# A change to a kernel

A Trainium2 kernel in raw Bass. Each change is traced through the code before it is run; then its result is given, and at the end why.

## The inputs

From the reference program:

~~~python
D_MODEL = 1024
BATCH = 1
SEQ = 512
DEPTH = 2
DEC_BATCH = 8
DEC_SEQ = 8
PAST_LEN = 2048
PAGE_SIZE = 128
N_A_LAYERS = DEPTH // 2
N_B_LAYERS = DEPTH - N_A_LAYERS
A_EXPAND = 128
A_HEADS = D_MODEL // A_EXPAND
A_DK = A_EXPAND
A_DV = D_MODEL // A_HEADS
A_CHUNK = 64
B_HEADS = 16
B_HEAD_DIM = D_MODEL // B_HEADS
Q_BLOCK = 128
D_FF = ((8 * D_MODEL // 3 + 255) // 256) * 256
RMS_EPS = 1e-6
MASK_VALUE = -1e30
MIN_F = 1e-30
kernel_name = 'hgrn2_fox_yoco_step'
F32 = jnp.float32
_drawn_inputs = setup_inputs
def setup_inputs(seed: int = 0) -> dict:
    key = jax.random.key(seed)
    ks = jax.random.split(key, 24)
    n_pages = PAST_LEN // PAGE_SIZE
    n_used = DEC_BATCH * n_pages
    n_pool = (5 * n_used + 3) // 4
    res = (2 * DEPTH) ** -0.5
    sd = D_MODEL ** -0.5
    def nrm(k, shape, s):
        return s * jax.random.normal(k, shape, F32)
    def gain(k, shape):
        return 1.0 + 0.05 * jax.random.normal(k, shape, F32)
    page_table = jax.random.permutation(ks[6], n_pool)[:n_used].reshape(DEC_BATCH, n_pages).astype(jnp.int32)
    return {
        'x_prompt': nrm(ks[0], (BATCH, SEQ, D_MODEL), 1.0),
        'x_sample': nrm(ks[1], (DEC_BATCH, DEC_SEQ, D_MODEL), 1.0),
        'state_hgrn': nrm(ks[2], (N_A_LAYERS, DEC_BATCH, A_HEADS, A_DK, A_DV), 0.5),
        'cache_k': nrm(ks[3], (n_pool, PAGE_SIZE, B_HEADS, B_HEAD_DIM), 1.0),
        'cache_v': nrm(ks[4], (n_pool, PAGE_SIZE, B_HEADS, B_HEAD_DIM), 1.0),
        'cache_logf': jax.nn.log_sigmoid(3.0 + jax.random.normal(ks[5], (n_pool, PAGE_SIZE, B_HEADS), F32)),
        'page_table': page_table,
        'a_norm': gain(ks[7], (N_A_LAYERS, D_MODEL)),
        'a_w_in': nrm(ks[8], (N_A_LAYERS, D_MODEL, 2 * A_HEADS * A_DK + 2 * A_HEADS * A_DV), sd),
        'a_lb': nrm(ks[9], (N_A_LAYERS, A_HEADS * A_DK), 0.5),
        'a_onorm': gain(ks[10], (N_A_LAYERS, A_DV)),
        'a_w_out': nrm(ks[11], (N_A_LAYERS, A_HEADS * A_DV, D_MODEL), sd * res),
        'kv_norm': gain(ks[12], (D_MODEL,)),
        'w_kvf': nrm(ks[13], (D_MODEL, 2 * B_HEADS * B_HEAD_DIM + B_HEADS), sd),
        'b_f': 3.0 + nrm(ks[14], (B_HEADS,), 0.1),
        'k_norm': gain(ks[15], (B_HEAD_DIM,)),
        'b_norm': gain(ks[16], (N_B_LAYERS, D_MODEL)),
        'b_wq': nrm(ks[17], (N_B_LAYERS, D_MODEL, B_HEADS * B_HEAD_DIM), sd),
        'q_norm': gain(ks[18], (N_B_LAYERS, B_HEAD_DIM)),
        'b_wo': nrm(ks[19], (N_B_LAYERS, B_HEADS * B_HEAD_DIM, D_MODEL), sd * res),
        'ffn_norm': gain(ks[20], (DEPTH, D_MODEL)),
        'w_gate_up': nrm(ks[21], (DEPTH, D_MODEL, 2 * D_FF), sd),
        'w_down': nrm(ks[22], (DEPTH, D_FF, D_MODEL), (D_FF ** -0.5) * res),
    }
def setup_inputs(seed=0):
    import zlib
    import numpy as np
    out = dict(_drawn_inputs(seed))
    spreads = {}
    factors = {'cache_logf': 2.934, 'a_onorm': 3.198, 'b_norm': 8.0, 'q_norm': 8.0}
    for name, (base, spread) in spreads.items():
        noise = np.random.default_rng([zlib.crc32(name.encode()), seed]).standard_normal(out[name].shape)
        drawn = base * np.exp(spread * noise) if base else spread * noise
        out[name] = __import__('jax').numpy.asarray(drawn.astype(out[name].dtype))
    for name, factor in factors.items():
        out[name] = (out[name] * factor).astype(out[name].dtype)
    return out
~~~

## The kernel

This version passes the check below. Parts that the changes do not touch are left out, as marked.

~~~python
from contextlib import ExitStack
import numpy as np
import concourse.bass as bass
from concourse import mybir
F32 = mybir.dt.float32
F32R = mybir.dt.float32r
I32 = mybir.dt.int32
ACT = mybir.ActivationFunctionType
ALU = mybir.AluOpType
AX = mybir.AxisListType
P = 128
D = 1024
KD = D // P
SEQ = 512
NB, NQ = 8, 8
# ... lines 16 to 19 left out
BH, DH = 16, 64
FF = 2816
KF = FF // P
PAGES, PAGE = 16, 128
PAST = PAGES * PAGE
# ... lines 25 to 35 left out
def shape_constants():
# ... lines 37 to 39 left out
    c = {
# ... lines 41 to 43 left out
        "c_headmean": (i[:, None] // DH == i[None, :] // DH) / DH,
# ... lines 45 to 52 left out
        "c_rowhead": np.tile(np.repeat(i[:, None] // NQ % 2 == np.arange(2)[None, :], DH, axis=1), (1, 2)),
# ... lines 54 to 62 left out
class Core:
# ... lines 64 to 67 left out
    def page(self, sp, b, p):
        at = b * PAGES + p
# ... lines 70 to 217 left out
def hgrn_layer(k, gain, next_weights):
    nc, ps = k.nc, k.ps
# ... lines 220 to 230 left out
    with ExitStack() as st:
# ... lines 232 to 261 left out
        with nc.Block() as block:
# ... lines 263 to 304 left out
            def _(pe):
# ... lines 306 to 321 left out
                def tile(out, a, b):
                    return pe.matmul(out, a, b, start=True, stop=True, skip_group_check=True)
                def scores(h):
                    kk, qq = keys[:, h % 2], q[:, h % 2]
                    pe.wait_ge(e["decayed"], h + 1)
                    pe.wait_ge(e["evicted"], UNITS * h + V + 1)
                    if h > 0:
                        if turns[h] == 6:
                            pe.wait_ge(e["logged"], h)
                        else:
                            pe.wait_ge(first.raw, 4)
                        pe.wait_ge(e["keyrows"], h)
                        pe.wait_ge(e["squared"], h)
                    for c in range(4):
                        pe.transpose(ps[:, turns[h], c * P:(c + 1) * P], v[:, c * P:(c + 1) * P], k.ident[:])
                        pe.transpose(ps[:, turns[h] + 1, c * P:(c + 1) * P], kd[:, c * P:(c + 1) * P], k.ident[:])
                    pe.transpose(ps[0:NS, 4, 384:512], v[:, SEQ:T], k.ident[:])
                    pe.transpose(ps[0:NS, 3, 384:512], kd[:, SEQ:T], k.ident[:]).then_inc(e["turned"], 1)
                    pe.wait_ge(e["even"], h + 1)
                    if h > 0:
                        pe.wait_ge(e["attended"], h)
                        pe.wait_ge(e["placed"], h)
                    for a in range(4):
                        for l in range(DIAG + 1):
                            for c in range(4):
                                cols = slice(a * P + 32 * c, a * P + 32 * (c + 1))
                                left, right = (kk, qq) if l == DIAG else (x[l], x[l])
                                at = a % 2 * 192 + l * 32
                                tile(ps[rows(c), 2 + a // 2, at:at + 32], left[:, cols], right[:, cols])
                        for c in (0, 2):
                            s = a * P + 32 * c
                            tile(ps[rows(c), 4, a * 96:a * 96 + 32], x[5][:, s:s + 32], x[5][:, s + 32:s + 64])
                        for c in (0, 1):
                            s = a * P + 32 * c
                            tile(ps[rows(c), 4, a * 96 + 32:a * 96 + 96], x[6][:, s:s + 32], x[6][:, a * P + 64:(a + 1) * P])
                    for l in range(SLEVELS + 1):
                        for c in range(2):
                            cols = slice(SEQ + 32 * c, SEQ + 32 * (c + 1))
                            left, right = (kk, qq) if l == SLEVELS else (x[l], x[l])
                            mm = tile(ps[rows(c), 2, 384 + l * 32:384 + (l + 1) * 32], left[:, cols], right[:, cols])
                    mm.then_inc(e["scored"], 1)
# ... lines 363 to 372 left out
                def outputs(h):
# ... lines 374 to 382 left out
                    for b in range(NB):
                        for r in (slice(0, 64), slice(64, P)):
                            mm = pe.matmul(ps[r, 5, b * NQ:(b + 1) * NQ], s0[:, b, r], qd[:, h % 2, SEQ + b * NQ:SEQ + (b + 1) * NQ],
                                           start=False, stop=True, skip_group_check=True)
# ... lines 387 to 404 left out
                for p in range(H):
# ... lines 406 to 409 left out
                    if p >= 1:
                        scores(p - 1)
# ... lines 412 to 420 left out
                scores(H - 1)
# ... lines 422 to 561 left out
            def _(dve):
                STEPS = LEVELS + 1
                def lower_bound():
                    dve.wait_ge(first.late, 16 * len(k.late_loads))
                    dve.tensor_scalar(k.qn8[:], k.qn[:], DH ** -0.5, None, ALU.mult)
# ... lines 567 to 702 left out
class PastDecay:
    TURN, SUM, SPILL, FETCH, STORE, NEW, STORE_NEW, SHIFT = 7, 9, 3, 5, 14, 11, 14, 17
    PAGES_AT = 20
    def __init__(self, k, pages, shift):
        self.k, self.pages, self.shift = k, pages, shift
        self.shifted, self.spilled = (k.sem("pd_" + n) for n in ("shifted", "spilled"))
        self.pages_loaded, self.gather, self.newloaded = (k.sem("pd_" + n) for n in ("pages", "gathered", "newloaded"))
# ... lines 710 to 712 left out
    def load_pages(self, sp):
        k = self.k
        sp.dma_start(self.pages[:], k.w["page_table"].rearrange("b p -> (b p)").unsqueeze(1)).then_inc(self.pages_loaded, 16)
    def fetch(self, pool):
        pool.wait_ge(self.pages_loaded, 16)
        pool.indirect_dma_start(self.gathered, None, self.k.w["cache_logf"].rearrange("n t h -> n (t h)"),
                                bass.IndirectOffsetOnAxis(ap=self.pages[:, 0:1], axis=0)).then_inc(self.gather, 16)
    def room(self, st, x_at):
# ... lines 721 to 725 left out
        self.off, self.lnew = k.sb(st, "pd_off", [P, PAGES + 1]), k.sb(st, "pd_lnew", [P, NQ])
# ... lines 727 to 747 left out
    def load_shift(self, sp):
        sp.wait_ge(self.newstored, 32)
        for c in range(4):
            for a in range(2):
                at = a * DH + c * 2 * NQ
# ... lines 753 to 822 left out
    def pool_new(self, pool):
# ... lines 824 to 834 left out
        pool.wait_ge(self.offset, PAGES + 1)
        pool.tensor_scalar(self.cnew[:, 0, :], tile[:, at], self.off[:, PAGES:PAGES + 1], None, ALU.subtract).then_inc(self.cum, 1)
# ... lines 837 to 843 left out
class Pages:
# ... lines 845 to 847 left out
    def __init__(self, k):
# ... lines 849 to 852 left out
        self.order, n = [], 0
        while len(self.order) < 2 * NB * PAGES:
            if n < NB * PAGES:
                self.order += [("k", n), ("k", n + 1)] if n % 2 == 0 else []
            self.order += [("v", m) for m in self.mixed_at(n)]
            n += 1
        self.index = {page: l for l, page in enumerate(self.order)}
    def mixed_at(self, n):
        last, lag = NB * PAGES, self.LAG
        if n < last:
            return [n - lag] if n >= lag else []
        return [m for m in (last - lag + 2 * (n - last), last - lag + 2 * (n - last) + 1) if m < last]
    def add(self, homes):
        self.homes += homes
    def home(self, which, m):
        return self.homes[self.index[which, m] % self.HOMES]
    def done(self, which, m):
        l = self.index[which, m]
        return self.loaded[l % self.HOMES], (l // self.HOMES + 1) * 16
    def load(self, sp, l, number=None):
        which, m = self.order[l]
        if number is None:
            number = self.number(sp, l)
        sp.dma_start(self.homes[l % self.HOMES], self.caches[which][bass.ds(number, 1)].rearrange("o t n -> t (o n)")
                     ).then_inc(self.loaded[l % self.HOMES], 16)
    def number(self, sp, l):
        _, m = self.order[l]
        return self.k.page(sp, m // PAGES, m % PAGES)
def attention(k, kf, qf, vrows, oT, past, pages, row_stored, room):
    nc, ps = k.nc, k.ps
    e = {n: k.sem("at_" + n) for n in (
        "const", "fixed", "selected", "filled", "scored", "saved", "mx", "max", "exp", "sum", "inv", "queries", "tailed",
        "vnew", "mixed", "om", "rload", "newrows", "selloaded", "headed")}
    u = {n: k.sem("pa_" + n) for n in (
        "const", "rounded", "ones", "qhigh", "khigh", "qlow", "klow", "rows", "scored", "max", "exp", "inv", "scaled", "mixed", "done")}
    copied = {n: k.sem("at_copied_" + n) for n in ("act", "dve")}
    nextw = {n: k.sem("at_next_" + n) for n in ("loaded", "high", "low")}
    G, C, J = 4, 4, KD
    KSTEPS, LAST = NB * PAGES, NB * PAGES + 11
    RING, KSLOTS = 3, 4
    MIX_BANK, UNIT_BANK, OUT_BANK = 5, 6, 7
    TILE, VW = 2 * 2 * NQ, 2 * P
    U, PR, PT = 8, 3, 2
    FIRST_UNIT, PAIR_STEPS = 20, 15
    TURN_LAG, MIX_LAG, OUT_LAG = 2, 4, 11
    def exp_step(c, half):
        return PAGES * (c + 1) + (2 + half if c < NB - 1 else 1)
    def prob_step(c, half):
        return PAGES * (c + 1) + (5 if c < NB - 1 else 2) + half
    mixed_last = {m // PAGES: n for n in range(LAST) for m in pages.mixed_at(n) if m % PAGES == PAGES - 1}
    def out_step(c):
        return mixed_last[c] + 1
    def unit_at(n, lag):
        j, i = divmod(n - lag - FIRST_UNIT, PAIR_STEPS)
        return U * j + i if 0 <= j < KD and i < U else None
    def mix_at(n):
        w = unit_at(n, MIX_LAG)
        return w // 2 if w is not None and w % 2 == 0 else None
    ring, ordinal = {}, {"act": {}, "dve": {}}
    def enter(entry, engine):
        ring[entry] = len(ring)
        ordinal[engine][ring[entry]] = len(ordinal[engine])
    for n in range(LAST + 2):
        if n < KSTEPS:
            enter(("key", n, 0), "act")
            enter(("key", n, 1), "dve")
# ... lines 919 to 926 stand in the diff
                    enter(("prob", c, 2 * half), "act")
                    enter(("prob", c, 2 * half + 1), "dve")
            if n == prob_step(c, 1):
                enter(("new", c), "dve")
# ... lines 931 to 936 stand in the diff
    def ring_bank(n):
        return ps[:, 2 + n % RING, :]
    def tile(c):
        return slice(TILE * c, TILE * (c + 1))
    at = [k.pages_at]
    def put(name, shape, dt=F32):
        size = 4
        for d in shape[1:]:
            size *= d
        first, at[0] = at[0], at[0] + (size + 31) // 32 * 32
        return nc.alloc_sbuf_tensor_at("at_" + name, shape, dt, offset=first)
    qa, ka = (put(n, [P, 2, SEQ], F32R) for n in ("qa", "ka"))
    qb, kb = (put(n, [DH + 4, 2, SEQ], F32R) for n in ("qb", "kb"))
    upr, upt = put("upr", [P, PR, SEQ]), put("upt", [P, PT, SEQ])
    assert at[0] >= k.pages_at + 4 * (2 * KF * P + D)
    causal_r, ident_r = put("causal_r", [P, P], F32R), put("ident_r", [P, P], F32R)
    unm, utot, uinv = (put(n, [P, U]) for n in ("unm", "utot", "uinv"))
    causal = upr[:, 0, 0:P]
    kt, pr, pp = put("kt", [P, KSLOTS, SEQ]), put("pr", [P, 2, PAST]), put("pp", [P, PAGES, P])
    qp = put("qp", [P, 2, J, TILE])
    rowr, sel, rowsel = put("rowr", [P, 2, SEQ], F32R), put("sel", [P, G, P]), put("rowsel", [P, G, P], F32R)
    rowl, rown = put("rowl", [2 * BH, P], F32R), put("rown", [2 * BH, NB, NQ], F32R)
    scausal, pickq, rowhead = put("scausal", [P, NQ]), put("pickq", [P, 2 * C * NQ]), put("rowhead", [P, VW])
    mx, tot, nm, total, inv = (put(n, [P, w]) for n, w in (("mx", G + 1), ("tot", 3), ("nm", 1), ("total", 1), ("inv", 2)))
    stail, ptail, om = put("stail", [P, NQ]), put("ptail", [P, NQ]), put("om", [P, VW])
    far = put("pages", [P, 2, D])
    assert at[0] <= nc.sbuf_top, (at[0], nc.sbuf_top)
    vn, ptt, headrow = room[0:NQ, 0:D], room[0:NQ, D:D + P], room[0:2 * BH, D + P:D + 2 * P]
    pages.add([far[:, 0, :], far[:, 1, :], vrows[:, 4, :]])
    assert len(pages.homes) == pages.HOMES
    sample = lambda flat: flat.rearrange("p (j n) -> p j n", j=KD)[:, :, SEQ:T]
    ks, qs = sample(kf), sample(qf)
    def packed(b, r):
        t = qp[DH * r:DH * (r + 1), b % 2]
        return bass.AP(t.tensor, t.offset + r * NQ, [list(t.ap[0]), [C * TILE + 2 * NQ, 2], [TILE, C], [1, NQ]])
    def query(b, r):
        return qs[DH * r:DH * (r + 1), :, b * NQ:(b + 1) * NQ].rearrange("p (a j) n -> p a j n", a=2)
    def pairs(rows, c):
        return rows.rearrange("p (a c n) -> p c a n", a=2, c=C)[:, c]
    def unit(w):
# ... lines 977 to 979 left out
    with nc.Block() as block:
        @block.sync
        def _(sp):
            AHEAD = pages.HOMES // 2 + 2
            def page(l):
                number = pages.number(sp, l)
                if l >= pages.HOMES:
                    which, m = pages.order[l - pages.HOMES]
# ... lines 988 to 991 left out
                elif l == pages.HOMES - 1:
                    sp.wait_ge(row_stored, 128)
                pages.load(sp, l, number)
            def row(b):
                if b >= 2:
                    sp.wait_ge(e["scored"], PAGES * (b - 1))
                sp.dma_start(rowr[:, b % 2, :].bitcast(F32), k.neg_decay[b * BH:(b + 1) * BH].rearrange("h s (g n) -> (h s g) n", g=4)
                             ).then_inc(e["rload"], 16)
            def new_values(c):
                if c >= 1:
                    sp.wait_ge(e["mixed"], c * PAGES)
                sp.dma_start(vn, k.out["v_sample"][c].rearrange("q h d -> q (h d)")).then_inc(e["vnew"], 16)
            def unit_rows(j):
# ... lines 1005 to 1008 left out
                sp.dma_start(qb[DH + 2:DH + 4].bitcast(F32), k.cum_prompt[0:2, 2 * j:2 * j + 2]).then_inc(u["rows"], 16)
                sp.dma_start(kb[DH:DH + 2].bitcast(F32), k.cum_prompt[2:4, 2 * j:2 * j + 2]).then_inc(u["rows"], 16)
# ... lines 1011 to 1013 left out
            for l in range(pages.EARLY, pages.EARLY + 2):
# ... lines 1015 to 1017 left out
            for l in range(pages.EARLY + 2, pages.EARLY + 6):
# ... lines 1019 to 1025 left out
            for l in range(pages.EARLY + 6, pages.HOMES):
# ... lines 1027 to 1030 left out
            l = pages.HOMES
            for n in range(LAST + AHEAD):
                if n % PAGES == AHEAD + 1 and 2 <= n // PAGES + 1 < NB:
                    row(n // PAGES + 1)
# ... lines 1035 to 1039 left out
                while l < len(pages.order) and (l < pages.index["k", n // 2 * 2] if n < KSTEPS else True):
                    page(l)
                    l += 1
                    if n >= KSTEPS and pages.order[l - 1][1] % 2 == 1:
# ... lines 1044 to 1046 left out
        def _(pe):
# ... lines 1048 to 1050 left out
            def key(n, f):
                q, a = divmod(n, 2)
                if a == 0 and f == 0:
                    for p in range(2):
                        pe.wait_ge(*pages.done("k", 2 * q + p))
                x = ring["key", n, f]
                reuse(x)
                for i in range(2):
                    j = C * a + 2 * f + i
                    for p in range(2):
                        mm = pe.transpose(ring_bank(x)[:, (2 * i + p) * P:(2 * i + p + 1) * P],
                                          pages.home("k", 2 * q + p)[:, j * P:(j + 1) * P], k.ident[:])
                mm.then_inc(e["filled"], 1)
            def scores(n):
                b, group, a, half = n // PAGES, n // 4, n % 2, n // 2 % 2
                if n % 4 == 0 and group >= 2:
                    pe.wait_ge(e["saved"], group - 1)
                if n % PAGES == 0:
                    pe.wait_ge(e["queries"], 2 * b + 2)
                wait_copied(pe, ring["key", n, 0])
                wait_copied(pe, ring["key", n, 1])
                for c in range(C):
                    mm = pe.matmul(ps[tile(c), group % 2, half * 2 * P:(half + 1) * 2 * P], qp[:, b % 2, C * a + c, :],
                                   kt[:, (2 * n + c // 2) % KSLOTS, c % 2 * 2 * P:(c % 2 + 1) * 2 * P],
                                   start=n % 4 == 0, stop=False, skip_group_check=True)
                if n % 4 == 3:
                    if n % PAGES == 3:
                        pe.wait_ge(e["rload"], 16 * b + 16)
                        pe.wait_ge(e["selected"], 1)
                    mm = pe.matmul(ps[:, group % 2, :], rowsel[:, group % G, :], rowr[:, b % 2, :], start=False, stop=True,
                                   skip_group_check=True)
                mm.then_inc(e["scored"], 1)
            def tail(b):
                n = ring["tail", b]
                bank = ring_bank(n)
                reuse(n)
                if b == 0:
                    pe.wait_ge(e["const"], 48)
                    pe.wait_ge(e["newrows"], 32)
                    pe.wait_ge(e["fixed"], 2)
                pe.matmul(bank[:, 0:NQ], rowl[:], rown[:, b, :], start=True, stop=False, skip_group_check=True)
                pe.matmul(bank[:, 0:NQ], k.ident[:], scausal[:], start=False, stop=False, skip_group_check=True)
                for a in range(2):
                    for c in range(C):
                        mm = pe.matmul(bank[tile(c), 0:NQ], qp[:, b % 2, C * a + c, :], ks[:, C * a + c, b * NQ:(b + 1) * NQ],
                                       start=False, stop=a == 1, skip_group_check=True)
                mm.then_inc(e["filled"], 1)
# ... lines 1098 to 1108 left out
            def mix(m):
                c, p = divmod(m, PAGES)
                pe.wait_ge(*pages.done("v", m))
                if p == 0 and c > 0:
                    pe.wait_ge(e["om"], c)
                if p % 4 == 0:
                    wait_copied(pe, ring["prob", c, p // 4])
                rows = pages.home("v", m)
                for t in range(C):
                    out = ps[tile(t), MIX_BANK, 0:VW].rearrange("p (a n) -> p a n", a=2)
                    mm = pe.matmul(out, pp[:, p, tile(t)], pairs(rows, t), start=p == 0, stop=False, skip_group_check=True)
                if p == PAGES - 1:
                    wait_copied(pe, ring["new", c])
                    pe.wait_ge(e["vnew"], (c + 1) * 16)
                    for t in range(C):
                        out = ps[tile(t), MIX_BANK, 0:VW].rearrange("p (a n) -> p a n", a=2)
                        mm = pe.matmul(out, ptt[:, tile(t)], pairs(vn, t), start=False, stop=True, skip_group_check=True)
                mm.then_inc(e["mixed"], 1)
            def pick(c):
                n = ring["pick", c]
                pe.wait_ge(e["om"], c + 1)
                reuse(n)
                for a in range(2):
                    mm = pe.matmul(ring_bank(n)[:, a * C * NQ:(a + 1) * C * NQ], om[:, a * P:(a + 1) * P],
                                   pickq[:, a * C * NQ:(a + 1) * C * NQ], start=True, stop=True)
                mm.then_inc(e["filled"], 1)
            def unit_score(w):
                j, a, i = unit(w)
                n = width(w)
                if w == 0:
                    pe.wait_ge(u["rounded"], 2)
                if w % U == 0:
                    pe.wait_ge(u["rows"], 32 * j + 32)
                    pe.wait_ge(u["qhigh"], 4 * j + 4)
                    pe.wait_ge(u["khigh"], 4 * j + 4)
                    pe.wait_ge(u["qlow"], 2 * j + 2)
                    pe.wait_ge(u["klow"], 2 * j + 2)
                if w > 0:
                    pe.wait_ge(u["exp"], w)
                out = ps[:, UNIT_BANK, 0:n]
                pe.matmul(out, qa[:, a, i * P:(i + 1) * P], ka[:, a, 0:n], start=True, stop=False)
                pe.matmul(ps[:, UNIT_BANK, i * P:n], ident_r[:], causal_r[:], start=False, stop=False)
                pe.matmul(out, qb[:, a, i * P:(i + 1) * P], kb[:, a, 0:n], start=False, stop=True).then_inc(u["scored"], 1)
            def unit_turn(w):
                n = ring["unit", w]
                pe.wait_ge(u["scaled"], w + 1)
                reuse(n)
                for c in range(width(w) // P):
                    mm = pe.transpose(ring_bank(n)[:, c * P:(c + 1) * P], upr[:, w % PR, c * P:(c + 1) * P], k.ident[:])
                mm.then_inc(e["filled"], 1)
            def unit_mix(t):
                j, _, i = unit(2 * t)
                if i == 0 and j > 0:
                    pe.wait_ge(u["done"], j)
# ... lines 1163 to 1185 stand in the diff
                            probabilities(c, 2 * half)
# ... lines 1187 to 1199 stand in the diff
                x = ring["key", n, 0]
                act.wait_ge(e["filled"], x + 1)
                if n >= 2:
                    act.wait_ge(e["scored"], n - 1)
                act.activation(kt[:, 2 * n % KSLOTS, :], ring_bank(x), ACT.Copy).then_inc(copied["act"], 1)
            def save(group):
                b, g = divmod(group, G)
                act.wait_ge(e["scored"], 4 * group + 4)
                if b >= 2:
                    act.wait_ge(e["filled"], ring["prob", b - 2, g] + 1)
                act.activation(pr[:, b % 2, g * SEQ:(g + 1) * SEQ], ps[:, group % 2, :], ACT.Identity, bias=past.shift[:, b:b + 1]
                               ).then_inc(e["saved"], 1)
            def exponentials(c, half):
                if half == 0:
                    act.wait_ge(e["max"], c + 1)
                    if c > 0:
                        act.wait_ge(e["sum"], c)
                        act.wait_ge(e["filled"], ring["new", c - 1] + 1)
                    act.activation(ptail[:], stail[:], ACT.Exp, bias=nm[:, 0:1], accum_out=tot[:, 2:3]).then_inc(e["exp"], 1)
                rows = pr[:, c % 2, half * D:(half + 1) * D]
                act.activation(rows, rows, ACT.Exp, bias=nm[:, 0:1], accum_out=tot[:, half:half + 1]).then_inc(e["exp"], 1)
            def probability(c, g):
                n = ring["prob", c, g]
                act.wait_ge(e["filled"], n + 1)
                if c > 0:
                    act.wait_ge(e["mixed"], (c - 1) * PAGES + 4 * g + 4)
                act.activation(pp[:, 4 * g:4 * g + 4, :], ring_bank(n).rearrange("p (a n) -> p a n", a=4), ACT.Copy
                               ).then_inc(copied["act"], 1)
            def query_high(j):
                if j == 0:
                    act.wait_ge(row_stored, 128)
                else:
                    act.wait_ge(u["scored"], U * j)
                for a in range(2):
                    own = slice(DH * a, DH * (a + 1))
                    for out in (qa[own, a, :], qb[0:DH, a, :]):
                        act.activation(out, qf[own, j * T:j * T + SEQ], ACT.Copy).then_inc(u["qhigh"], 1)
            def unit_exponential(w):
                n = width(w)
                act.wait_ge(u["max"], w + 1)
                if w >= PR:
                    act.wait_ge(e["filled"], ring["unit", w - PR] + 1)
                if w >= U:
                    act.wait_ge(u["inv"], w - U + 1)
                act.activation(upr[:, w % PR, 0:n], ps[:, UNIT_BANK, 0:n], ACT.Exp, bias=unm[:, w % U:w % U + 1],
                               accum_out=utot[:, w % U:w % U + 1]).then_inc(u["exp"], 1)
            def unit_copy(w):
                n, x = width(w), ring["unit", w]
                act.wait_ge(e["filled"], x + 1)
                if w >= PT:
                    act.wait_ge(u["mixed"], (w - PT) // 2 + 1)
                act.activation(upt[:, 0, 0:n], ring_bank(x)[:, 0:n], ACT.Copy).then_inc(copied["act"], 1)
            def output(j):
                act.wait_ge(u["mixed"], 4 * j + 4)
                act.activation(oT[:, j * T:j * T + SEQ], ps[:, OUT_BANK, :], ACT.Copy).then_inc(u["done"], 1)
            act.wait_ge(past.shifted, 128)
            for n in range(LAST + 2):
                if n < KSTEPS:
                    key(n)
                if n == 0:
                    act.wait_ge(e["selloaded"], 16)
                    act.activation(rowsel[:], sel[:], ACT.Copy).then_inc(e["selected"], 1)
# ... lines 1262 to 1269 stand in the diff
                            exponentials(c, half)
                w = unit_at(n, 1)
                if w is not None:
                    unit_exponential(w)
                w = unit_at(n, TURN_LAG)
                if w is not None and w % 2 == 0:
                    unit_copy(w)
                for c in range(NB):
                    for half in range(2):
                        if n == prob_step(c, half):
                            probability(c, 2 * half)
                j, i = divmod(n - FIRST_UNIT, PAIR_STEPS)
                if i == OUT_LAG and 0 <= j < KD:
                    output(j)
                if n == FIRST_UNIT - 8:
                    query_high(0)
                    act.wait_ge(u["const"], 16)
                    act.activation(causal_r[:], causal, ACT.Copy).then_inc(u["rounded"], 1)
# ... lines 1288 to 1293 stand in the diff
        @block.gpsimd
        def _(pool):
            raw, high, low = (r[:, 0:KD, :] for r in k.ring)
            pool.wait_ge(row_stored, 128)
            for rows in (qb, kb):
                pool.memset(rows[DH:DH + 4].bitcast(F32), 1.0).then_inc(u["ones"], 1)
            for j in range(KD):
                if j > 0:
                    pool.wait_ge(u["scored"], U * j)
                for a in range(2):
                    own, other = slice(DH * a, DH * (a + 1)), slice(DH * (1 - a), DH * (2 - a))
                    for rows in (own, other):
                        pool.tensor_copy(ka[rows, a, :], kf[own, j * T:j * T + SEQ]).then_inc(u["khigh"], 1)
                for a in range(2):
                    own, other = slice(DH * a, DH * (a + 1)), slice(DH * (1 - a), DH * (2 - a))
                    pool.wait_ge(u["khigh"], 4 * j + 2 * a + 2)
                    pool.tensor_tensor(kb[0:DH, a, :], kf[own, j * T:j * T + SEQ], ka[own, a, :].bitcast(F32), ALU.subtract
                                       ).then_inc(u["klow"], 1)
                    pool.wait_ge(u["qhigh"], 4 * j + 2 * a + 1)
                    pool.tensor_tensor(qa[other, a, :], qf[own, j * T:j * T + SEQ], qa[own, a, :].bitcast(F32), ALU.subtract
                                       ).then_inc(u["qlow"], 1)
            pool.wait_ge(nextw["high"], 1)
            pool.wait_ge(u["mixed"], 4 * KD)
            pool.tensor_tensor(low, raw, high.bitcast(F32), ALU.subtract).then_inc(nextw["low"], 1)
        @block.vector
        def _(dve):
            def key(n):
                x = ring["key", n, 1]
                dve.wait_ge(e["filled"], x + 1)
                if n >= 2:
                    dve.wait_ge(e["scored"], n - 1)
                dve.tensor_copy(kt[:, (2 * n + 1) % KSLOTS, :], ring_bank(x)).then_inc(copied["dve"], 1)
            def group_max(group):
                b, g = divmod(group, G)
                dve.wait_ge(e["saved"], group + 1)
                dve.tensor_reduce(mx[:, g:g + 1], pr[:, b % 2, g * SEQ:(g + 1) * SEQ], AX.X, ALU.max).then_inc(e["mx"], 1)
            def maximum(c):
                dve.wait_ge(e["mx"], G * c + G)
                dve.wait_ge(e["tailed"], 2 * c + 2)
                if c > 0:
                    dve.wait_ge(e["exp"], 3 * c)
                dve.tensor_reduce(nm[:], mx[:], AX.X, ALU.max, negate=True).then_inc(e["max"], 1)
            def tail(b):
                n = ring["tail", b]
                dve.wait_ge(e["filled"], n + 1)
                if b > 0:
                    dve.wait_ge(e["exp"], 3 * b)
                dve.tensor_scalar(stail[:], ring_bank(n)[:, 0:NQ], past.shift[:, b:b + 1], None, ALU.add).then_inc(e["tailed"], 1)
                dve.wait_ge(e["tailed"], 2 * b + 1)
                dve.tensor_reduce(mx[:, G:G + 1], stail[:], AX.X, ALU.max).then_inc(e["tailed"], 1)
                dve.wait_ge(e["tailed"], 2 * b + 2)
                dve.sem_inc(copied["dve"], 1)
            def queries(b):
                if b >= 2:
                    dve.wait_ge(e["scored"], PAGES * (b - 1))
                for r in range(2):
                    dve.tensor_copy(packed(b, r), query(b, r)).then_inc(e["queries"], 1)
            def probability(c, g):
                n = ring["prob", c, g]
                dve.wait_ge(e["filled"], n + 1)
                if c > 0:
                    dve.wait_ge(e["mixed"], (c - 1) * PAGES + 4 * g + 4)
                dve.tensor_copy(pp[:, 4 * g:4 * g + 4, :], ring_bank(n).rearrange("p (a n) -> p a n", a=4)
                                ).then_inc(copied["dve"], 1)
            def new_probabilities(c):
                n = ring["new", c]
                dve.wait_ge(e["filled"], n + 1)
                if c > 0:
                    dve.wait_ge(e["mixed"], c * PAGES)
# ... lines 1363 to 1370 left out
            def outputs(c):
                dve.wait_ge(e["inv"], c + 1)
                dve.wait_ge(e["mixed"], (c + 1) * PAGES)
# ... lines 1374 to 1380 left out
                                ring_bank(n)[:, 0:J * NQ].rearrange("p (j n) -> p j n", j=J)).then_inc(copied["dve"], 1)
            def unit_max(w):
                n, s = width(w), slice(w % U, w % U + 1)
                dve.wait_ge(u["scored"], w + 1)
                if w >= U:
                    dve.wait_ge(u["exp"], w - U + 1)
                dve.tensor_reduce(unm[:, s], ps[:, UNIT_BANK, 0:n], AX.X, ALU.max, negate=True).then_inc(u["max"], 1)
            def unit_scale(w):
                n, s = width(w), slice(w % U, w % U + 1)
                dve.wait_ge(u["exp"], w + 1)
                if w >= U:
                    dve.wait_ge(u["scaled"], w - U + 1)
                dve.reciprocal(uinv[:, s], utot[:, s]).then_inc(u["inv"], 1)
                dve.wait_ge(u["inv"], w + 1)
                dve.tensor_scalar(upr[:, w % PR, 0:n], upr[:, w % PR, 0:n], uinv[:, s], None, ALU.mult).then_inc(u["scaled"], 1)
            def unit_copy(w):
                n, x = width(w), ring["unit", w]
                dve.wait_ge(e["filled"], x + 1)
                if w >= PT:
                    dve.wait_ge(u["mixed"], (w - PT) // 2 + 1)
                dve.tensor_copy(upt[:, 1, 0:n], ring_bank(x)[:, 0:n]).then_inc(copied["dve"], 1)
            dve.memset(qp[:], 0.0).then_inc(e["fixed"], 1)
            dve.wait_ge(e["fixed"], 1)
            queries(0)
            dve.wait_ge(past.shifted, 128)
            for n in range(LAST + 2):
                w = unit_at(n, 1)
                if w is not None:
                    unit_max(w)
                for c in range(NB):
                    if n == out_step(c):
                        outputs(c)
                if n < KSTEPS:
                    key(n)
                if n % 4 == 1 and 5 <= n <= KSTEPS + 1:
                    group_max(n // 4 - 1)
                    if n % PAGES == 1:
                        maximum(n // PAGES - 1)
                if w is not None:
                    unit_scale(w)
# ... lines 1421 to 1428 stand in the diff
                            probability(c, 2 * half + 1)
                    if n == prob_step(c, 1):
                        new_probabilities(c)
                        sums(c)
# ... lines 1433 to 1438 stand in the diff
                    queries(n // PAGES + 1)
class Split:
    def __init__(self, k, oT, high, low):
        self.k, self.o, self.high, self.low = k, oT[:].rearrange("p (k n) -> p k n", n=T), high, low
        self.rounded, self.rest = k.sem("sr_high"), k.sem("sr_low")
    def scalar(self, act):
        for f in range(KD):
            act.activation(self.high[:, f, :], self.o[:, f, :], ACT.Copy).then_inc(self.rounded, 1)
    def vector(self, dve):
        for f in range(KD):
            dve.wait_ge(self.rounded, f + 1)
            dve.tensor_tensor(self.low[:, f, :], self.o[:, f, :], self.high[:, f, :].bitcast(F32), ALU.subtract).then_inc(self.rest, 1)
def trunk(k, name, gains, layer, w_first, split=None, heads=None, ready=0, begun=0, small=None, spilled=False):
    nc, ps, gain = k.nc, k.ps, gains[f"ffn{layer}"]
    e = {n: k.sem(f"{name}_{n}") for n in (
        "weighed", "high", "low", "used", "freed", "streamed", "squared", "added", "summed", "logged", "rstd", "xhigh", "xlow",
        "gated", "silu", "scaled", "mixed", "product", "fhigh", "flow")}
    loaded = [k.sem(f"{name}_loaded{s}") for s in range(2)]
    restored = [k.sem(f"{name}_restored{f}") for f in range(KD)] if spilled else []
    CHUNKS = 2
    UNITS = [("o", f) for f in range(KD)] + [(g, i) for i in range(KF) for g in "gu"] + [
        ("d" if c < CHUNKS - 1 else "D", f) for f in range(KD) for c in range(CHUNKS)]
    TAIL = len(UNITS)
    if heads:
        UNITS += [("f", 0)] + [(g, j) for g in "qkv" for j in range(KD)]
    N = len(UNITS)
    at = {u: n for n, u in enumerate(UNITS)}
    outputs = [n for n in range(N) if UNITS[n][0] != "d"]
    place = {n: m for m, n in enumerate(outputs)}
    KW = KF // CHUNKS
    sources = {"o": (w_first, 0), "g": (k.w["w_gate_up"][layer], 0), "u": (k.w["w_gate_up"][layer], FF),
               "d": (k.w["w_down"][layer], 0), "D": (k.w["w_down"][layer], 0),
               "f": (k.w["w_kvf"], 2 * D), "q": (k.w["b_wq"][0], 0), "k": (k.w["w_kvf"], 0), "v": (k.w["w_kvf"], D)}
    sh, sl = k.fh[:, 0:KD, :], k.fh[:, KD:2 * KD, :]
    def kind(n):
        return UNITS[n][0] if 0 <= n < N else ""
    def width(n):
        return BH if kind(n) == "f" else P
    def depth(n):
        return KW if kind(n) in "dD" else KD
    def output(n):
# ... lines 1480 to 1486 left out
    with ExitStack() as st:
        sb = lambda n, shape, dt=F32: k.sb(st, f"{name}_{n}", shape, dt)
        wraw, wh, wl = k.ring
        if small is None:
# ... lines 1491 to 1766 left out
class AttentionInputs:
    def __init__(self, k, row_stored, past, pages):
        self.k, self.row_stored, self.past, self.pages = k, row_stored, past, pages
        fh, fl = k.fh_plain, k.fl_plain
        self.kf, self.qf = fh[:, 0:KD * T], fh[:, KD * T:2 * KD * T]
        self.vrows, self.krows = (fl[:, i * 5 * D:(i + 1) * 5 * D].rearrange("p (c n) -> p c n", c=5) for i in range(2))
# ... lines 1773 to 1801 left out
    def past_transfers(self, sp, n, xlow, squared):
# ... lines 1803 to 1813 left out
        if n == past.PAGES_AT:
            sp.wait_ge(past.stored, 32)
            for l in range(Pages.EARLY):
                self.pages.load(sp, l)
# ... lines 1818 to 1836 left out
    def row_stores(self, sp, used, units):
# ... lines 1838 to 1845 left out
        store("v", self.vrows, 0, e["valrows"])
        store("k", self.krows, 0, e["keyrows"])
        sp.wait_ge(used, units)
        store("v", self.vrows, 1, e["valrows"])
# ... lines 1850 to 1863 left out
        k, e, ps = self.k, self.e, self.k.ps
# ... lines 1865 to 1922 left out
    def scalar(self, act, n):
        k, e, ps, sq, c4 = self.k, self.e, self.k.ps, self.sq, self.c4
# ... lines 1925 to 1964 left out
        if self.value(n - 1):
            j = self.units[n - 1][1]
            act.wait_ge(e["valturned"], j + 1)
            act.activation(self.vrows[:, 0:4, j * P:(j + 1) * P], ps[:, 6, :].rearrange("p (c n) -> p c n", c=4), ACT.Copy)
            act.activation(self.vrows[0:NS, 4, j * P:(j + 1) * P], ps[0:NS, 7, 0:P], ACT.Copy).then_inc(e["valrows"], 1)
# ... lines 1970 to 1988 left out
        k, e, ps, c4 = self.k, self.e, self.k.ps, self.c4
# ... lines 1990 to 2029 left out
OUTS = [("y_prompt", (1, SEQ, D)), ("y_sample", (NB, NQ, D)), ("hgrn_prompt", (1, 1, H, P, P)),
        ("k_prompt", (1, SEQ, BH, DH)), ("v_prompt", (1, SEQ, BH, DH)), ("logf_prompt", (1, SEQ, BH)),
        ("hgrn_sample", (1, NB, H, P, P)), ("k_sample", (NB, NQ, BH, DH)), ("v_sample", (NB, NQ, BH, DH)),
        ("logf_sample", (NB, NQ, BH))]
def program(nc, a, outs):
    with ExitStack() as stack:
# ... lines 2036 to 2039 left out
        k.ps = stack.enter_context(nc.psum_tensor("ps", [P, 8, 512], F32))
# ... lines 2041 to 2056 left out
        k.table = sb("table", [1, NB * PAGES], I32)
# ... lines 2058 to 2061 left out
        for half in range(2):
            k.late_loads += [(k.qn[half * DH:(half + 1) * DH, :], a["q_norm"][0].rearrange("(p o) -> p o", o=1)),
                             (k.kn[half * DH:(half + 1) * DH, :], a["k_norm"].rearrange("(p o) -> p o", o=1))]
# ... lines 2065 to 2068 left out
        with ExitStack() as wide:
            k.fh, k.fh_plain = k.both(wide, "f_h", [P, KF, T])
            with ExitStack() as ring:
# ... lines 2072 to 2080 left out
                pages = Pages(k)
                pages.add(blocks(k.xT[:].rearrange("p k n -> p (k n)"), 4) + blocks(k.fh_plain[:, 2 * KD * T:], 3) + blocks(spare, 3))
                heads = AttentionInputs(k, row_stored, past, pages)
# ... lines 2084 to 2086 left out
            attention(k, heads.kf, heads.qf, heads.vrows, oT, past, pages, row_stored, spare[:, 3 * D:])
# ... lines 2088 to 2111 left out
~~~

## The check

Each version is built for the chip and then run in the instruction-level simulator with its race detector on. The run must end, and the outputs must be finite and agree with the reference within bounds. A version can fail by a data race, a semaphore race, a deadlock, NaN or inf, wrong values, a read of memory that it has not written, or a refusal by the build. The simulator fills memory that was never written with NaN and refuses most reads of bytes that still belong to an earlier tile.

## Change 1, to the kernel above

~~~diff
--- before.py
+++ after.py
@@ -919,8 +919,6 @@
         w = unit_at(n, TURN_LAG)
         if w is not None:
             enter(("unit", w), "act" if w % 2 == 0 else "dve")
-        if n < KSTEPS and n % PAGES == 12:
-            enter(("tail", n // PAGES), "dve")
         for c in range(NB):
             for half in range(2):
                 if n == prob_step(c, half):
@@ -931,6 +929,8 @@
         for c in range(NB):
             if n == out_step(c):
                 enter(("pick", c), "dve")
+        if n < KSTEPS and n % PAGES == 12:
+            enter(("tail", n // PAGES), "dve")
     def wait_copied(eng, n):
         name = "act" if n in ordinal["act"] else "dve"
         eng.wait_ge(copied[name], ordinal[name][n] + 1)
@@ -1163,23 +1163,16 @@
                 for a in range(2):
                     wait_copied(pe, ring["unit", 2 * t + a])
                 for c in range(i + 1):
-                    for a in range(2):
-                        mm = pe.matmul(ps[DH * a:DH * (a + 1), OUT_BANK, i * P:(i + 1) * P],
-                                       vrows[:, c, (2 * j + a) * DH:(2 * j + a + 1) * DH], upt[:, a, c * P:(c + 1) * P],
-                                       start=c == 0, stop=c == i, skip_group_check=True)
+                    for q in range(4):
+                        mm = pe.matmul(ps[tile(q), OUT_BANK, i * P:(i + 1) * P], vrows[:, c, 2 * j * DH + TILE * q:2 * j * DH + TILE * (q + 1)],
+                                       upt[:, q // 2, c * P:(c + 1) * P], start=c == 0, stop=c == i, skip_group_check=True)
                 mm.then_inc(u["mixed"], 1)
             for n in range(LAST + 2):
                 if n < KSTEPS:
                     key(n, 0)
                     key(n, 1)
-                if 1 <= n <= KSTEPS:
-                    scores(n - 1)
-                if mix_at(n) is not None:
-                    unit_mix(mix_at(n))
                 if unit_at(n, TURN_LAG) is not None:
                     unit_turn(unit_at(n, TURN_LAG))
-                if n < KSTEPS and n % PAGES == 12:
-                    tail(n // PAGES)
                 for c in range(NB):
                     for half in range(2):
                         if n == prob_step(c, half):
@@ -1187,13 +1180,19 @@
                             probabilities(c, 2 * half + 1)
                     if n == prob_step(c, 1):
                         new_probabilities(c)
-                for m in pages.mixed_at(n):
-                    mix(m)
                 for c in range(NB):
                     if n == out_step(c):
                         pick(c)
                 if unit_at(n, 0) is not None:
                     unit_score(unit_at(n, 0))
+                if n < KSTEPS and n % PAGES == 12:
+                    tail(n // PAGES)
+                if 1 <= n <= KSTEPS:
+                    scores(n - 1)
+                for m in pages.mixed_at(n):
+                    mix(m)
+                if mix_at(n) is not None:
+                    unit_mix(mix_at(n))
         @block.scalar
         def _(act):
             def key(n):
@@ -1262,8 +1261,6 @@
                 if n == 2:
                     act.wait_ge(e["headed"], 16)
                     act.activation(rowl[:], headrow, ACT.Copy).then_inc(e["fixed"], 1)
-                if n % 4 == 0 and 4 <= n <= KSTEPS:
-                    save(n // 4 - 1)
                 for c in range(NB):
                     for half in range(2):
                         if n == exp_step(c, half):
@@ -1288,6 +1285,8 @@
                     act.activation(ident_r[:], k.ident[:], ACT.Copy).then_inc(u["rounded"], 1)
                 if i == U + 1 and 0 <= j < KD - 1:
                     query_high(j + 1)
+                if n % 4 == 0 and 4 <= n <= KSTEPS:
+                    save(n // 4 - 1)
             act.wait_ge(nextw["loaded"], 16)
             act.wait_ge(u["scored"], U * KD)
             act.activation(k.ring[1][:, 0:KD, :], k.ring[0][:, 0:KD, :], ACT.Copy).then_inc(nextw["high"], 1)
@@ -1421,8 +1420,6 @@
                 w = unit_at(n, TURN_LAG)
                 if w is not None and w % 2 == 1:
                     unit_copy(w)
-                if n < KSTEPS and n % PAGES == 12:
-                    tail(n // PAGES)
                 for c in range(NB):
                     for half in range(2):
                         if n == prob_step(c, half):
@@ -1433,6 +1430,8 @@
                 for c in range(NB):
                     if n == out_step(c):
                         finish(c)
+                if n < KSTEPS and n % PAGES == 12:
+                    tail(n // PAGES)
                 if n == 0:
                     queries(1)
                 if n % PAGES == 4 and 2 <= n // PAGES + 1 < NB:
~~~

### Trace

1. Hunks in order.
 - Ring table: `enter(("tail", ...))` moves from before the prob entries to after `pick`.
 - PE `unit_mix`: two 64-column matmuls become four 32-column ones into OUT_BANK 7, using `vrows`, `upt`, `tile(q)`.
 - PE loop: `scores(n - 1)`, `mix` and `unit_mix` move to the end of a step, and `tail` moves after `unit_score`. Semaphores touched: `scored`, `mixed`, `u["mixed"]`, `filled`.
 - ACT loop: `save` (banks 0/1, `pr`, `saved`) moves to the step's end.
 - DVE loop: `tail` (`stail`, `mx`, `tailed`, `copied`) moves after `finish`.

2. Do ring numbers match issue order? The table runs key 0, key 1, unit, prob, prob, new, pick, tail. The PE runs `key`, `key`, `unit_turn`, `probabilities` twice, `new_probabilities`, `pick`, `tail`. DVE runs `key`, `unit_copy`, `probability`, `new_probabilities`, `finish`, `tail`. ACT has only keys, even units and even probs, in that order. All three agree.

3. New `unit_mix` operands. TILE = 2*2*8 = 32. For q = 0..3 the output partitions are 32q..32q+31 and the weight columns 128j+32q..+31. `upt[:, q // 2]` gives head 0 to q = 0, 1 and head 1 to q = 2, 3, the same product as before. Column starts 0/32/64/96 are legal by the Trainium skill's TensorE page. K is 128, so row tiles do not differ. `start=c == 0` clears bits only in its own quadrant of the bank; columns of earlier i are finished, and their data stays. Correct.

4. `save` later on ACT. `save(3)` runs at the end of step 16. DVE `group_max(3)` at step 17 waits `saved` 4, `maximum(0)` follows, and `exponentials(0, 0)` comes at step 18. For c = 7, `save(31)` is at step 128 and `exponentials` at 129. On PE, `scores(8)` at step 9 needs `saved` 1, which `save(0)` gives in step 4. No cycle.

5. `scores` later on PE. At step n, ACT `key(n)` waits `scored` n-1, that is `scores(n-2)`, issued at the end of PE step n-1. So key copies in step n do not need the moved call of the same step. A prob entry that reuses a key bank of its own step is therefore served.

6. `unit_mix` later on PE. Does anything ahead of it in a step depend on it? `unit_copy(w)` on ACT holds `act.wait_ge(u["mixed"], (w - PT) // 2 + 1)`. With TURN_LAG 2 and MIX_LAG 4, the unit turned in step n has w two above the first unit mixed in step n, so for an even i of at least 2 the copy needs that very mix. Previously the mix was issued before `unit_turn`. Now it waits behind the prob, new and pick entries.

7. When does a later entry of the step need that copy? RING is 3, so entry x+3 takes the bank of entry x. The body of `reuse` is left out, but the banks are `2 + n % RING`, and overwriting bank x before its copy has read it would itself be a hazard. Three entries after the unit are present at `prob_step(c, 1)`: prob, prob, new. For c < 7 that is n = 16(c+1)+6: 22, 38, 54, ...
 - n = 22: 22-22 = 0, unit 0. `w >= PT` is false, so no wait.
 - n = 38: 16 = 15+1, unit 9, on DVE. It needs `mixed` (9-2)//2+1 = 4, given by `unit_mix(3)` at step 30. Closed.
 - n = 54: 32 = 30+2, j = 2, i = 2, unit 18, on ACT. It needs `mixed` 16//2+1 = 9, which is `unit_mix(8)`. `mix_at(54)`: 54-24 = 30, j = 2, i = 0, w = 16, t = 8. That is this same step.

8. Following step 54. PE turns unit 18 into entry x, then `probabilities(2, 2)` is x+1, `probabilities(2, 3)` is x+2, and `new_probabilities(2)` is x+3, in bank 2 + x % 3. No pick or tail lies between them (54 % 16 = 6, and pick follows new). PE waits for unit 18's ACT copy. ACT stands in `unit_copy(18)` at `u["mixed"]` >= 9, with only 8 reached by `unit_mix(7)` (w = 14, step 45). The ninth increment sits behind PE's wait in its own in-order queue. Neither can move.

9. `mix` later: its increments serve `probability` and `new_probabilities` with pages of the preceding decode sequence. `LAG` is left out, so its tightest count is not settled here; the finding does not need it.

10. Weighing: the cycle PE new-entry reuse → ACT `unit_copy(18)` → PE `unit_mix(8)` is fixed by program order and independent of timing. The reliance is on `reuse` guarding the bank by its copy; without that, the same place would be a race. No earlier fault was found. The forecast is a deadlock at step 54.

Verdict before the run: it deadlocks (chance of passing: 4 in 100).

### Result

The version deadlocked.

~~~text
DeadlockException: Deadlock detected!
simulate(): machine quiescent with 20 timeline(s) still parked — deadlock:
  core 0 I-17585: parked on SemWait { wait: SyncWait { sync_type: semaphore, id: 218, ant_name: Some("at_copied_act"), wait_mode: sem_ge_imm, wait_value: Some(70), wait_reg: None }, receive_overhead_ns: 29 }
  core 0 I-20696: parked on SemWait { wait: SyncWait { sync_type: semaphore, id: 216, ant_name: Some("pa_mixed"), wait_mode: sem_ge_imm, wait_value: Some(9), wait_reg: None }, receive_overhead_ns: 8 }
  core 0 I-21362: parked on SemWait { wait: SyncWait { sync_type: semaphore, id: 211, ant_name: Some("pa_scored"), wait_mode: sem_ge_imm, wait_value: Some(24), wait_reg: None }, receive_overhead_ns: 35 }
[cut]
~~~

## Trying a fix

Step 8 found it. `at_copied_act` 70 is the PE wait for the copy of unit 18: 55 keys, 10 even units, 5 probs. `pa_mixed` 9 is the wait in `unit_copy(18)`. `unit_mix(8)` must be issued before `new_probabilities(2)`. Step 131 has the same trap with unit 60.

~~~diff
--- before.py
+++ after.py
@@ -1174,4 +1174,6 @@
                 if unit_at(n, TURN_LAG) is not None:
                     unit_turn(unit_at(n, TURN_LAG))
+                if mix_at(n) is not None:
+                    unit_mix(mix_at(n))
                 for c in range(NB):
                     for half in range(2):
@@ -1192,6 +1194,4 @@
                 for m in pages.mixed_at(n):
                     mix(m)
-                if mix_at(n) is not None:
-                    unit_mix(mix_at(n))
         @block.scalar
         def _(act):
~~~

`unit_mix(8)` needs only the copies of units 16 and 17, made in steps 52 and 53, so its increment frees `unit_copy(18)` before the prob and new entries need the bank. The other moves stay. The remaining risk is the later `mix`, whose `LAG` is left out; the range of `mixed_last` allows at most 22, which leaves `new_probabilities` its counts one step early. Left-out waits of the page loads are a smaller risk. Chance of passing: 90 in 100.

The patched version passed the check.

The run confirms that placing `unit_mix` ahead of the prob and new entries removes the deadlock; on a chip the patched version was not run. It cures the fault and gives up only the place of `unit_mix` at the step's end. The cause calls the first parked wait PE's outright, a reading that rests on the left-out body of `reuse`. Besides steps 54 and 131, steps 86 and 118 held the trap, with units 36 and 54. `unit_mix(8)` needs more than the copies of units 16 and 17: it also waits for `u["done"]` at 2, which `output(1)` gives in step 46. Of the entries of step 54, only the new one takes unit 18's bank; the two prob entries take the banks of the step's keys. The other hunks passed together; none is proven alone.

## Why change 1 failed

The rule is in the code: an increment may not sit behind a wait that needs it. Before the change, `unit_mix` stood ahead of `unit_turn`, so the count for a unit's copy was always issued before any entry that reuses the copy's bank. The Trainium skill's TensorE page keeps MATMULs in program order, so a chip would hang too; not run.

The trace in hindsight. The forecast of a deadlock was right, and step 8 decided it. Step 7 rested on the unprinted body of `reuse`; the parked waits and the passing run support that reading. Step 9 left `mix` open because `LAG` is not printed; the patched version keeps `mix` late and passes, which settles that doubt for the simulator. The trace named no second fault.

To carry over. When a call that increments a semaphore is moved later in its engine's queue, check whether any wait now ahead of it depends on that increment, directly or through other engines. Here the wait was for a ring bank that another engine's copy must free, and that copy needed the increment.
